# A change to a kernel

A Trainium2 kernel in Tile. Each change is traced through the code before it is run; then its result is given, and at the end why.

## The inputs

From the reference program:

~~~python
D_MODEL = 1024
BATCH = 1
SEQ = 256
DEPTH = 1
MEM_LEN = 256
EPS = 1e-6
NEG_INF = -1e30
BIG = 1e30
GLA_HEADS = 4
GLA_DK = 64
GLA_DV = 128
GLA_RANK = 16
GLA_TAU = 16.0
GLA_CHUNK = 64
NSA_HEADS = 8
NSA_KV_GROUPS = 2
NSA_HPG = NSA_HEADS // NSA_KV_GROUPS
NSA_DH = 64
CMP_BLOCK = 32
CMP_STRIDE = 16
CMP_HIDDEN = 128
SLC_BLOCK = 64
SLC_TOPK = 16
WINDOW = 512
Q_BLOCK = 128
REL_BUCKETS = 32
REL_MAX_DIST = 2048
XA_HEADS = 4
XA_DH = D_MODEL // XA_HEADS
PEER_HEADS = 8
PEER_NKEYS = 128
PEER_EXPERTS = PEER_NKEYS * PEER_NKEYS
PEER_TOPK = 16
PEER_DKEY = 128
PEER_TOKEN_CHUNK = 128
IN_SIZES = (GLA_HEADS * GLA_DK, GLA_HEADS * GLA_DK, GLA_HEADS * GLA_DV, GLA_HEADS * GLA_DV, GLA_RANK,
            NSA_HEADS * NSA_DH,
            NSA_KV_GROUPS * NSA_DH, NSA_KV_GROUPS * NSA_DH,
            NSA_KV_GROUPS * NSA_DH, NSA_KV_GROUPS * NSA_DH,
            NSA_KV_GROUPS * NSA_DH, NSA_KV_GROUPS * NSA_DH,
            NSA_HEADS * 3)
IN_COLS = sum(IN_SIZES)
def setup_inputs(seed=0):
    out = dict(first_inputs(seed))
    for name, value in second_inputs(seed + 1).items():
        if name != "x":
            out[name + "_2"] = value
    return out
def setup_inputs(seed=0):
    import zlib
    import numpy as np
    out = dict(_drawn_inputs(seed))
    spreads = {}
    factors = {'cmp_pos_k': 3.948,
     'norm_xattn': 5.137,
     'norm_mem': 4.408,
     'norm_mix_g_2': 4.223,
     'hgrn_lb_logits_2': 7.907,
     'hgrn_norm_g_2': 21.767,
     'hyena_conv_b_2': 27.736,
     'filt_b1_2': 7.199,
     'filt_freq1_2': 8.0,
     'filt_b2_2': 5.998,
     'filt_freq2_2': 27.942,
     'filt_decay_2': 4.368,
     'norm_ffn_g_2': 31.128,
     'norm_final_g_2': 22.975,
     'norm_ffn': 4.978}
    for name, (base, spread) in spreads.items():
        noise = np.random.default_rng([zlib.crc32(name.encode()), seed]).standard_normal(out[name].shape)
        drawn = base * np.exp(spread * noise) if base else spread * noise
        out[name] = jnp.asarray(drawn.astype(out[name].dtype))
    for name, factor in factors.items():
        out[name] = (out[name] * factor).astype(out[name].dtype)
    return out
~~~

## The kernel

This version passes the check below. Parts that the changes do not touch are left out, as marked.

~~~python
import math
from contextlib import ExitStack
import numpy as np
import concourse.bacc as _bacc
import concourse.bass as bass
import concourse.tile as tile
from concourse import mybir
from concourse.bass_utils import run_bass_kernel_spmd
F32 = mybir.dt.float32
F32R = mybir.dt.float32r
BF = mybir.dt.bfloat16
I32 = mybir.dt.int32
U32 = mybir.dt.uint32
# ... lines 14 to 16 left out
PSUM = bass.MemoryType.PSUM
DRAM = bass.MemoryType.DRAM
T = 256
D = 1024
P = 128
EPS = 1e-6
NEG = -1e30
NBANK = {"lin": 3, "bank": 4, "aux": 1}
LEVELS = (1, 2, 4, 8, 16, 32, 64)
def _wt(w):
    k, n = w.shape
    return w.reshape(k // P, P, n // P, P).transpose(2, 1, 0, 3).reshape(n // P, P, -1)
def _wk(w):
    k, n = w.shape
    return w.reshape(4, 2, P, n // 512, 512).transpose(3, 0, 2, 1, 4).reshape(n // 512, 4, P, 1024)
def _col(v):
    return np.ascontiguousarray(v.reshape(-1, P).T)
def _bucket(dist):
    n = np.maximum(dist, 0)
    nf = np.maximum(n, 1).astype(np.float32)
    lr = np.log(nf / np.float32(16)) / np.float32(math.log(2048 / 16))
    large = np.minimum(16 + (lr * np.float32(16)).astype(np.int32), 31)
    return np.where(n < 16, n, large)
# ... lines 40 to 46 stand in the diff
        mk[:, li] = (s[:, None] // (2 * m) == s // (2 * m)) & (s[:, None] // m != s // m)
    c["masks"] = mk.reshape(P, -1)
    t = np.arange(T)
    end = np.arange(15) * 16 + 31
    c["cmask"] = np.any(t[:, None] >= end[None, :], axis=1).astype(np.float32).reshape(2, P).T
    hp = np.arange(P) // 32
    c["blk"] = (hp[:, None] == np.arange(4)[None, :]).astype(np.float32)
    f = np.arange(256)
    ang = 2 * np.pi / 512 * ((t[:, None] * f[None, :]) % 512)
    nyq = np.where(t % 2 == 0, 1.0, -1.0)
    fc, fs = np.cos(ang), np.sin(ang)
    fcz, fsu = fc[:, :P].copy(), fs[:, :P].copy()
    fcz[:, 0] = nyq
    fsu[:, 0] = nyq
    c["dft"] = np.concatenate([fc, fs, fsu, fcz], 1).astype(np.float32).reshape(2, P, 768).transpose(1, 0, 2)
# ... lines 62 to 66 left out
    c["idft"] = np.concatenate([ic, isn], 0).astype(np.float32).reshape(4, P, T).transpose(1, 0, 2)
    pos = np.arange(T, dtype=np.float32)
    tn = pos / np.float32(255)
    bands = np.linspace(1e-4, 15, 16, dtype=np.float32)
    a = (np.float32(2.0 * math.pi / T) * pos)[:, None] * bands[None, :]
    c["feat"] = np.concatenate([tn[:, None], np.cos(a), -np.sin(a)], 1).astype(np.float32).T
    c["negt"] = -tn.reshape(2, P).T
    return c
def _layout(i):
    o = {k: np.ascontiguousarray(v) for k, v in _constants().items()}
    a = {k: np.asarray(v) for k, v in i.items()}
    o["x"] = a["x"].reshape(2, P, D).transpose(1, 0, 2)
    o["mem"] = a["mem"].reshape(2, P, D).transpose(1, 0, 2)
    w = a["w_in"][0]
    offs = np.cumsum([0, 256, 256, 512, 512, 16, 512, 128, 128, 128, 128, 128, 128, 24])
    gq, gk, gv, gr, glr, nq, kc, vc, ks, vs, kw, vw, ng = [w[:, offs[n]:offs[n + 1]] for n in range(13)]
    nqp = nq.reshape(D, 2, 4, 64).transpose(0, 2, 1, 3).reshape(D, 512)
    o["w1t"] = _wt(np.concatenate([gq, gk, nqp, kc, vc, ks, kw], 1))
    o["w1glr"] = glr.reshape(8, P, 16).transpose(1, 0, 2).reshape(P, P)
    o["w1k"] = _wk(np.concatenate([gv, gr], 1))
    o["w1v"] = np.concatenate([vs, vw, ng], 1).reshape(4, 2, P, 280).transpose(0, 2, 1, 3).reshape(4, P, 560)
    o["gw2"] = a["gla_gate_w2"][0]
    o["gb"] = _col(a["gla_gate_b"][0])
    o["gon"] = a["gla_out_norm"][0].reshape(P, 1)
    for n in ("k", "v"):
        pos = a["cmp_pos_" + n][0].reshape(16, 2, 64).transpose(1, 2, 0).reshape(P, 16)
        o["cpos_" + n] = pos
        o["cw1_" + n] = a[f"cmp_{n}_w1"][0].reshape(16, P, P).transpose(1, 0, 2).reshape(P, 2048)
    w2 = a["cmp_k_w2"][0]
    o["cw2_k"] = np.concatenate([w2, w2], 1)
    o["cw2_v"] = a["cmp_v_w2"][0]
    rb = a["rel_bias"]
    tl = np.arange(P)
    dist = tl[:, None] + P - np.arange(256)[None, :]
    bt = rb[_bucket(dist)].transpose(0, 2, 1).copy()
    bt[np.broadcast_to((dist < 0)[:, None, :], bt.shape)] = np.float32(NEG)
    o["btab"] = bt.reshape(P, 8 * 256)
    t = np.arange(T)
    dc = t[:, None] - (np.arange(15) * 16 + 31)[None, :]
    ct = rb[_bucket(dc)].transpose(0, 2, 1).copy()
    ct[np.broadcast_to((dc < 0)[:, None, :], ct.shape)] = np.float32(NEG)
    o["ctab"] = ct.reshape(2, P, 8 * 15).transpose(1, 0, 2).reshape(P, 240)
# ... lines 109 to 117 left out
    o["nfin"] = np.broadcast_to(a["norm_final"], (P, D))
    o["nfin2"] = np.broadcast_to(a["norm_final_g_2"], (P, D))
    def dn(x):
        return x.reshape(P, P, 8, P).transpose(1, 3, 2, 0).reshape(P, P, 1024)
    def up(x):
        return x.reshape(P, P, 1024).transpose(1, 0, 2)
    o["p1_dn"] = dn(a["peer_down"][0])
    o["p1_up"] = up(a["peer_up"][0])
    o["p2_dn"] = dn(a["peer_u_2"][0])
    o["p2_up"] = up(a["peer_v_2"][0])
    w = a["w_in_2"][0]
    q, zf, zb, inp, og, hy, ga = np.split(w, [1024, 2048, 3072, 4096, 5120, 8192], axis=1)
# ... lines 130 to 132 left out
    o["hng"] = a["hgrn_norm_g_2"][0].reshape(P, 1)
# ... lines 134 to 136 left out
    o["fw3"] = a["filt_w3_2"][0].reshape(64, 2, 4, 256).transpose(2, 0, 1, 3).reshape(4, 64, 512)
    o["fcol"] = np.stack([a[n][0] for n in ("filt_b1_2", "filt_freq1_2", "filt_b2_2", "filt_freq2_2")], 1)
    fd = a["filt_decay_2"][0].reshape(2, 4, 256).transpose(1, 0, 2).reshape(4, 1, 512)
    o["fdec"] = np.broadcast_to(fd, (4, P, 512))
# ... lines 141 to 144 left out
    o["p2_wq"] = _wt(a["peer_w_q_2"][0])
    o["p2_sk"] = a["peer_subkeys_2"][0].transpose(3, 0, 1, 2).reshape(P, 2048)
# ... lines 147 to 151 left out
def _merge(*parts):
    parts = list(parts)
    while parts:
        for p in list(parts):
            if next(p, _END) is _END:
# ... lines 157 to 159 left out
def _run(it):
    for _ in it:
        pass
def _interleave(main, side, ratio):
    acc = 0.0
    for _ in main:
        acc += ratio
        while acc >= 1.0:
            acc -= 1.0
            if next(side, _END) is _END:
                acc = -1e9
    for _ in side:
        pass
class _Kernel:
    def __init__(self, tc, ctx, A):
        self.tc, self.nc, self.A = tc, tc.nc, A
        e = ctx.enter_context
        self.pc = e(tc.tile_pool(name="const", bufs=1))
        self.px = e(tc.tile_pool(name="xs", bufs=1))
        self.pw = e(tc.tile_pool(name="w", bufs=1))
        self.ps = e(tc.tile_pool(name="ps", bufs=1, space=PSUM))
        self.dr = e(tc.tile_pool(name="dr", bufs=1, space=DRAM))
        self.small = e(tc.tile_pool(name="small", bufs=4))
        self.alt = 0
# ... lines 184 to 189 stand in the diff
            n *= s
        t = self.ps.tile([P, 512], F32, name=tag, tag=tag, bufs=NBANK[tag])
        v = t[0:shape[0], 0:n]
        if len(shape) == 3:
            v = v.rearrange("p (a b) -> p a b", a=shape[1])
        elif len(shape) == 4:
            v = v.rearrange("p (a b c) -> p a b c", a=shape[1], b=shape[2])
        return v
    def const(self, name, shape, dtype=F32, pool=None):
        t = (pool or self.pc).tile(list(shape), dtype, name=name)
        self.after(self.nc.sync.dma_start(t, self.A[name]).ins, self.first)
        return t
    def load(self, src, n):
        wf = self.pw.tile([P, 1024], F32, name="wf", tag="wf", bufs=4)
# ... lines 204 to 213 stand in the diff
        with self.tc.high_priority(offset=1):
            wh = self.pw.tile([P, 1024], F32R, name="wh", tag="wh", bufs=3)
            hi = self.hi = nc.scalar.copy(wh[:, :n], wf[:, :n]).ins
            wl = self.pw.tile([P, 1024], F32R, name="wl", tag="wl", bufs=3)
            self.ahead += 1
            if 2 <= self.ahead <= 3:
                pool_lo = True
            eng = nc.gpsimd if pool_lo else nc.vector
            lo = eng.tensor_tensor(out=wl[:, :n], in0=wf[:, :n], in1=wh[:, :n].bitcast(F32), op=ALU.subtract).ins
            if not pool_lo:
                self.los.append(lo)
            if self.ahead == 3:
                self.after(hi, self.scaled[0])
                self.after(lo, self.scaled[1])
        return wh, wl
    def copy(self, out, in_):
        self.alt ^= 1
        if self.alt:
            self.nc.scalar.copy(out, in_)
        else:
            self.nc.vector.tensor_copy(out, in_)
    def mm3(self, out, a, b, start, stop):
# ... lines 236 to 238 left out
        self.mm = mm(out, a[1], b[0], start=False, stop=stop).ins
    def lin_t(self, w, tiles, x, evac):
        for nt in tiles:
            wh, wl = self.stream(w[nt])
            wh = wh.rearrange("p (c n) -> p c n", c=8)
            wl = wl.rearrange("p (c n) -> p c n", c=8)
            o = self.bank([P, T], "lin")
            for c in range(8):
                self.mm3(o, (wh[:, c], wl[:, c]), (x[0][:, c], x[1][:, c]), c == 0, c == 7)
            evac(nt, o)
            yield nt
    def lin_k(self, w, blocks, x, evac, n=512, pieces=range(4)):
        for nb in blocks:
            o = [self.bank([P, n], "lin") for _ in range(2)]
            for cp in pieces:
                wh, wl = self.stream(w[nb, cp], 2 * n)
                for t in range(2):
                    s = slice(t * P, t * P + P)
                    for c2 in range(2):
                        c = cp * 2 + c2
                        cs = slice(c2 * n, c2 * n + n)
                        self.mm3(o[t], (x[0][:, c, s], x[1][:, c, s]), (wh[:, cs], wl[:, cs]),
# ... lines 261 to 264 left out
    def rstd(self, ss, n, width):
        nc = self.nc
        r = self.small.tile([P, width], F32, name="rstd", tag="rstd%d" % width)
        nc.vector.tensor_scalar(r, ss, 1.0 / n, EPS, op0=ALU.mult, op1=ALU.add)
        self.pow = nc.gpsimd.tensor_tensor(r, r, self.mhalf[:, 0:1].to_broadcast([P, width]), op=ALU.pow).ins
        return r
    def square(self, x, ss, dve=False):
        scr = self.bank([P, 512], "lin")
# ... lines 273 to 276 left out
    def norm_rows(self, h, xn, urgent):
        nc = self.nc
        hv, xv = (y.rearrange("p t (a d) -> p t a d", a=2) for y in (h, xn))
        ss = [self.small.tile([P, 2], F32, name="ss", tag="ss") for _ in range(2)]
        for k in range(2):
            for t in range(2):
                self.square(hv[:, t, k], ss[t][:, k:k + 1], k == 0 and t == 1)
        r = [self.rstd_of(ss[t]) for t in range(2)]
        for t, k in ((0, 0), (0, 1), (1, 0)):
            nc.vector.tensor_scalar(xv[:, t, k], hv[:, t, k], r[t], None, op0=ALU.mult)
        nc.scalar.mul(xv[:, 1, 1], hv[:, 1, 1], r[1])
        self.ahead = 0 if urgent else 9
        return xn
    def rstd_of(self, ss):
        self.nc.vector.tensor_tensor(out=ss[:, 0:1], in0=ss[:, 0:1], in1=ss[:, 1:2], op=ALU.add)
        return self.rstd(ss[:, 0:1], D, 1)
    def to_cols(self, src, dst, chunks, gain=None, c0=0):
        nc = self.nc
        banks = [self.bank([P, 2, T]) for _ in chunks[::2]]
        for t in range(2):
            for n, c in enumerate(chunks):
                b = banks[n // 2][:, n % 2]
                nc.tensor.transpose(b[:, t * P:(t + 1) * P], src[:, t, (c - c0) * P:(c - c0 + 1) * P], self.ident)
                if t == 1:
                    self.split(dst, c, b, gain(c) if gain else None)
    def split(self, dst, c, src, gain=None):
        nc = self.nc
        if gain is None:
            nc.scalar.copy(dst[0][:, c], src)
            nc.vector.tensor_tensor(out=dst[1][:, c], in0=src, in1=dst[0][:, c].bitcast(F32), op=ALU.subtract)
        else:
            i = nc.scalar.activation(dst[0][:, c], src, AF.Identity, scale=gain).ins
            if c == 5:
                self.scaled = i, self.pow
            nc.vector.scalar_tensor_tensor(out=dst[1][:, c], in0=src, scalar=gain, in1=dst[0][:, c].bitcast(F32),
                                           op0=ALU.mult, op1=ALU.subtract)
    def cols(self, tag, pool=None):
        p = pool or self.px
        return (p.tile([P, 8, T], F32R, name=tag + "h", tag=tag + "h"), p.tile([P, 8, T], F32R, name=tag + "l", tag=tag + "l"))
    def norm_cols(self, h, gi, dst, pool, xn=None, urgent=False):
        xn = pool.tile([P, 2, D], F32, name="xn", tag="xn", bufs=1) if xn is None else xn
        self.norm_rows(h, xn, urgent)
        dst = dst or self.cols("xc")
        self.to_cols(xn, dst, range(8), lambda c: self.gains[:, gi * 8 + c:gi * 8 + c + 1])
        return dst
    def setup(self):
# ... lines 323 to 332 stand in the diff
    def sin_of(self, pool, src, b, fr, name):
        nc = self.nc
        x = pool.tile([64, T], F32, name=name + "x")
        nc.vector.tensor_scalar(x, src, b, fr, op0=ALU.add, op1=ALU.mult)
        n = pool.tile([64, T], F32, name="sn")
        mg = 12582912.0
        nc.vector.tensor_scalar(n, x, float(1.0 / (2 * math.pi)), mg, op0=ALU.mult, op1=ALU.add)
        nc.vector.tensor_scalar(n, n, mg, None, op0=ALU.subtract)
        c1 = 6.28125
        c2 = float(np.float32(math.floor((2 * math.pi - c1) * 2 ** 22) / 2 ** 22))
        c3 = float(np.float32(2 * math.pi - c1 - c2))
        for cc in (c1, c2, c3):
            nc.vector.scalar_tensor_tensor(out=x, in0=n, scalar=-cc, in1=x, op0=ALU.mult, op1=ALU.add)
# ... lines 346 to 349 left out
    def parts(self, pool, src, shape, name):
        nc = self.nc
        dst = [pool.tile(shape, F32R, name=name + y) for y in "hl"]
        for k in range(shape[1]):
            f = self.load(src[:, k], shape[2])[:, :shape[2]]
            nc.scalar.copy(dst[0][:, k], f)
            nc.vector.tensor_tensor(out=dst[1][:, k], in0=f, in1=dst[0][:, k].bitcast(F32), op=ALU.subtract)
        return dst
# ... lines 358 to 362 left out
    def filter_net(self, pool):
        nc = self.nc
        feat = self.const("feat", [33, T], pool=pool)
        fw1 = self.const("fw1", [33, 64], pool=pool)
        fw2 = self.const("fw2", [64, 64], pool=pool)
        fcol = self.const("fcol", [64, 4], pool=pool)
        o = self.bank([64, T], "aux")
        nc.tensor.matmul(o, fw1, feat, start=True, stop=True)
        h1 = self.sin_of(pool, o, fcol[:, 0:1], fcol[:, 1:2], "s1")
        o = self.bank([64, T], "aux")
        nc.tensor.matmul(o, fw2, h1, start=True, stop=True)
        return self.sin_of(pool, o, fcol[:, 2:3], fcol[:, 3:4], "s2")
    def filters(self, pool, h2):
        nc = self.nc
        self.kspec = self.dr.tile([P, 5, D], F32, name="kspec")
        negt = self.const("negt", [P, 2], pool=pool)
        m = self.dft_parts(pool)
        yield
        for n in range(4):
# ... lines 382 to 389 left out
            for t in range(2):
                fl = pool.tile([P, 512], F32, name="fl", bufs=2)
                nc.scalar.activation(fl, dec, AF.Exp, scale=negt[:, t:t + 1])
                o = self.bank([P, 512], "aux")
# ... lines 394 to 397 left out
                for x, op in ((0, ALU.add), (1, ALU.subtract)):
# ... lines 399 to 418 left out
    def block1_mix(self, mkT, mc, hm, pf):
        nc, A, tc = self.nc, self.A, self.tc
        with ExitStack() as st:
            pool = lambda name, bufs=1: st.enter_context(tc.tile_pool(name=name, bufs=bufs))
            p, pn = pool("b1"), pool("nsa")
            with tc.tile_pool(name="b1n", bufs=1) as px:
# ... lines 425 to 429 left out
            with tc.tile_pool(name="gla", bufs=1) as pg, tc.tile_pool(name="glaw", bufs=2) as pw:
                with tc.tile_pool(name="cmp", bufs=1) as pc:
# ... lines 432 to 438 left out
            with tc.tile_pool(name="filt", bufs=1) as pf:
# ... lines 440 to 443 left out
        nc, A = self.nc, self.A
# ... lines 445 to 482 left out
            nc.vector.tensor_copy(z["gT"][:, nt], o)
# ... lines 484 to 488 left out
        nc, A = self.nc, self.A
# ... lines 490 to 522 left out
    def gla_scores(self, pw, z):
        nc = self.nc
        Pp, Sp, gT, AT, AT01, masks = (z[n] for n in ("la", "sp", "gT", "AT", "AT01", "masks"))
        qT, kT = gT[:, 0:2], gT[:, 2:4]
# ... lines 527 to 574 left out
    def compress(self, p, pc, z):
# ... lines 576 to 584 left out
        hv = p.tile([P, 2, 4, 32], F32, name="hv")
        nc.vector.memset(hv, 0.0)
        for n, name in enumerate(("k", "v")):
# ... lines 588 to 597 left out
            for g in range(2):
                for half in range(2):
                    v = sh[:, g, half * 16:half * 16 + 240].rearrange("p (n j w) -> p w j n", w=2, j=8)[:, 0]
                    js = slice(half * 8, half * 8 + 8)
# ... lines 602 to 650 left out
    def nsa(self, p, pw, z, cat):
        nc = self.nc
        nqT, kvT, vv, btab = z["nqT"], z["kvT"], z["vv"], z["btab"]
        for cc in range(4):
# ... lines 655 to 657 left out
            for br in range(2):
                kT = kvT[gr, 2 + br]
                prs = []
                for i in range(2):
# ... lines 662 to 674 left out
                    gt = vv[:, i, 256:280].rearrange("p (h b) -> p h b", b=3)[:, 2 * cc:2 * cc + 2, 1 + br]
# ... lines 676 to 678 left out
                for i in range(2):
                    for x in range(2):
                        nc.tensor.transpose(b0[:, x, i * P:i * P + P], prs[i][:, x, 0:P], self.ident)
                        if i:
                            nc.tensor.transpose(b1[:, x], prs[i][:, x, P:T], self.ident)
                t0 = pw.tile([P, 2, T], F32, name="PT0", bufs=4)
                t1 = pw.tile([P, 2, P], F32, name="PT1", bufs=4)
                nc.scalar.copy(t0, b0)
                self.copy(t1, b1)
                PT.append((t0, t1))
                yield
            o = self.bank([P, T])
            nc.tensor.matmul(o, z["vb"][:, g, hp:hp + 2].rearrange("p a d -> p (a d)"), z["pcT"][:, g],
                             start=True, stop=False)
            for x in range(2):
                r = slice(x * 64, x * 64 + 64)
                for br in range(2):
                    vs = slice(br * P + g * 64, br * P + g * 64 + 64)
# ... lines 697 to 700 left out
    def mem_k(self, mc, mkT, tiles):
        yield from self.lin_t(self.A["xa_wk"], tiles, mc, lambda nt, o: self.copy(mkT[:, nt], o))
    def mem_v(self, mc, mv):
        yield from self.lin_k(self.A["xa_wv"], range(2), mc,
                              lambda nb, t, o: self.copy(mv[:, t, nb * 512:nb * 512 + 512], o))
    def cross(self, mkT, mv, mem_k, mem_v):
        nc, A, tc = self.nc, self.A, self.tc
        with tc.tile_pool(name="xa", bufs=2) as pw, tc.tile_pool(name="xa1", bufs=1) as p:
            x = self.norm_cols(self.h, 1, None, pw, urgent=True)
            _run(mem_k)
            qT = p.tile([P, 8, T], F32, name="xqT")
            _run(self.lin_t(A["xa_wq"], range(8), x, lambda nt, o: nc.scalar.mul(qT[:, nt], o, 1.0 / 16)))
            PT = p.tile([P, 2, 4, T], F32, name="xPT")
            prs = []
            for i in range(2):
                s = slice(i * P, i * P + P)
# ... lines 717 to 719 left out
                for h0 in range(0, 4, 2):
                    o = self.bank([P, 2, T])
                    for x2 in range(2):
                        for c in range(2):
                            ch = (h0 + x2) * 2 + c
                            nc.tensor.matmul(o[:, x2], qT[:, ch, s], mkT[:, ch], start=c == 0, stop=c == 1)
                    nc.vector.tensor_reduce(out=mx[:, h0:h0 + 2], in_=o, axis=AX.X, op=ALU.max, negate=True)
# ... lines 727 to 730 left out
                nc.vector.tensor_tensor(out=pr, in0=pr, in1=sm[:, :, None].to_broadcast([P, 4, T]), op=ALU.mult)
                prs.append(pr)
            cat = self.cols("xcat", p)
            next(mem_v)
            for i in range(2):
                s = slice(i * P, i * P + P)
                for h0 in range(0, 4, 2):
                    b = self.bank([P, 2, 2, P])
                    for m in range(2):
                        for x2 in range(2):
                            nc.tensor.transpose(b[:, m, x2], prs[i][:, h0 + x2, m * P:m * P + P], self.ident)
                    self.copy(PT[:, :, h0:h0 + 2, s], b)
            for h in range(4):
                if h == 2:
                    _run(mem_v)
                for c in range(2):
                    o = self.bank([P, T])
                    vs = slice(h * 256 + c * P, h * 256 + c * P + P)
                    for m in range(2):
# ... lines 750 to 759 stand in the diff
                o = self.bank([P, 4, P])
                hps = [b4 // 2 * 8 + b4 % 2 + 2 * x for x in range(4)]
                for x, hp in enumerate(hps):
                    if split_tiles:
                        nc.tensor.matmul(o[:, x], qT[:, hp, i * P:i * P + P], sk[:, hp], start=True, stop=True)
                    else:
                        h, pp = divmod(hp, 2)
                        r = slice(pp * 64, pp * 64 + 64)
                        nc.tensor.matmul(o[:, x], qT[r, h, i * P:i * P + P], sk[r, h], start=True, stop=True)
                nc.scalar.copy(s_sb[:, hps[0]:hps[0] + 7:2], o)
            yield 1
            v = pool.tile([P, 16, 16], F32, name="v16")
            ix = pool.tile([P, 16, 16], U32, name="ix16")
# ... lines 773 to 780 left out
            ixf = pool.tile([P, 16, 16], BF, name="ixf")
# ... lines 782 to 784 left out
            nc.vector.tensor_tensor(out=cand, in0=va[:, :, 0, :, None].to_broadcast([P, 8, 16, 16]),
                                    in1=va[:, :, 1, None, :].to_broadcast([P, 8, 16, 16]), op=ALU.add)
            yield 1
            ts = pool.tile([P, 8, 16], F32, name="ts")
            pos = pool.tile([P, 8, 16], U32, name="pos")
            for h in range(8):
                s = cand[:, h].rearrange("p a b -> p (a b)")
                nc.vector.max(ts[:, h, 0:8], s)
                nc.vector.max_index(pos[:, h, 0:8], ts[:, h, 0:8], s)
                nc.vector.match_replace(s, ts[:, h, 0:8], s, -3e38)
# ... lines 795 to 803 stand in the diff
                    self.after(nc.scalar.activation(g, g, AF.Exp).ins, self.hi)
                pu = pool.tile([P, 8, 16], U32, name="pu")
                if w == 0:
                    nc.vector.tensor_scalar(pu, pos, 4, None, op0=ALU.logical_shift_right)
                else:
                    nc.vector.tensor_scalar(pu, pos, 15, None, op0=ALU.bitwise_and)
                pf = pool.tile([P, 8, 16], BF, name="pf")
                nc.vector.tensor_copy(pf, pu)
                eq = pool.tile([P, 8, 16, 16], BF, name="eq")
                for h0 in range(0, 8, 4):
                    hs = slice(h0, h0 + 4)
                    n = 4 * 16
                    nc.vector.tensor_tensor(out=eq[:, hs].rearrange("p h k a -> p (h k) a"),
                                            in0=pf[:, hs].rearrange("p h k -> p (h k)")[:, :, None].to_broadcast([P, n, 16]),
                                            in1=io16[:, None, :].to_broadcast([P, n, 16]), op=ALU.is_equal)
                    nc.vector.tensor_tensor(out=eq[:, hs], in0=eq[:, hs],
                                            in1=ixv[:, hs, w, None, :].to_broadcast([P, 4, 16, 16]), op=ALU.mult)
                    yield 1
                    nc.vector.tensor_reduce(out=fin[:, w, hs], in_=eq[:, hs], axis=AX.X, op=ALU.add)
                    yield 1
            sm = pool.tile([P, 8], F32, name="gsm")
# ... lines 825 to 905 stand in the diff
                s = slice(t * P, t * P + P)
                for n in range(2):
                    ns = slice(n * 512, n * 512 + 512)
                    for j, w2, a2 in pieces:
                        self.mm3(acc[t][n], [y[:, s] for y in a2], [y[:, ns] for y in w2], j == 0, j == P - 1)
            yield 1
    def paced(self, it, lag):
        while True:
            with self.tc.issue_after(self.los[-1 - lag]):
                v = next(it, _END)
# ... lines 916 to 952 stand in the diff
        with tc.tile_pool(name="b2", bufs=1) as p:
            z = {"mg": p.tile([P, 8, T], F32, name="mg")}
            yc = self.cols("yc", p)
            with tc.tile_pool(name="hgA", bufs=1) as pa:
                self.hgrn_head(pa, z)
                with tc.tile_pool(name="hys", bufs=1) as pq, tc.tile_pool(name="hyw", bufs=2) as pw:
                    _run(self.hyena_in(pq, pw, x, z))
                    _interleave(self.hyena(pq, pw, z, yc), self.hgrn_in(pa, x, z, 0), 1.5)
                with tc.tile_pool(name="hgB", bufs=1) as pb, tc.tile_pool(name="hgw", bufs=2) as pw:
# ... lines 962 to 964 left out
                    z["masks"] = self.const("masks", [P, 7, P], I32, pool=pb)
                    def evac_k(nb, t, o):
                        s = slice((nb % 2) * 512, (nb % 2) * 512 + 512)
                        if nb < 2:
                            self.copy(z["v"][:, t, s], o)
# ... lines 970 to 973 left out
                    _interleave(self.hgrn_scores(pb, pw, z, 0),
                                _chain(self.hgrn_in(pa, x, z, 1), self.lin_k(A["w2k"], range(2), x, evac_k)), 1.0)
                    _interleave(self.hgrn_scores(pb, pw, z, 1),
# ... lines 977 to 979 left out
                    gates = self.lin_t(A["w2t"], range(48, 56), x,
                                       lambda nt, o: nc.scalar.activation(z["sg"][:, nt - 48], o, AF.Sigmoid))
                    _interleave(self.hgrn_out(pw, z, oc), gates, 2.0)
                    def prod(nt, o):
                        t = pw.tile([P, T], F32, name="yb", tag="yb")
                        nc.vector.tensor_tensor(out=t, in0=o, in1=z["sg"][:, nt], op=ALU.mult)
                        nc.gpsimd.tensor_tensor(out=z["mg"][:, nt], in0=z["mg"][:, nt], in1=t, op=ALU.add)
                    _run(self.lin_t(A["w_branch_a_2"], range(8), oc, prod))
# ... lines 988 to 990 left out
            _run(self.lin_k(A["w_out_2"], range(2), mc, self.residual))
    def gated(self, w, cols, g0, x, z, pw):
        nc = self.nc
        sg = {}
        def gate(nt, o):
            sg[0] = pw.tile([P, T], F32, name="sg", tag="sg")
            nc.scalar.activation(sg[0], o, AF.Sigmoid)
        def prod(nt, o):
            nc.vector.tensor_tensor(out=z["mg"][:, nt], in0=o, in1=sg[0], op=ALU.mult)
        for nt in range(8):
            yield from self.lin_t(self.A["w2t"], [g0 + nt], x, gate)
            yield from self.lin_t(w, [nt], cols, prod)
    def hgrn_head(self, p, z):
        nc = self.nc
        lbl = self.const("lbl", [P, 2, 8], pool=p)
        z["hng"] = self.const("hng", [P, 1], pool=p)
# ... lines 1007 to 1010 left out
        nc.vector.tensor_tensor(out=lbl, in0=lbl, in1=mx[:, None, :].to_broadcast([P, 2, 8]), op=ALU.subtract)
        nc.scalar.activation(lbl, lbl, AF.Exp)
        nc.vector.tensor_tensor(out=mx, in0=lbl[:, 0], in1=lbl[:, 1], op=ALU.add)
        nc.vector.reciprocal(mx, mx)
        nc.vector.tensor_tensor(out=lb, in0=lbl[:, 0], in1=mx, op=ALU.mult)
        nc.vector.tensor_scalar(om, lb, -1.0, 1.0, op0=ALU.mult, op1=ALU.add)
# ... lines 1017 to 1042 left out
            o_tok = pw.tile([P, 2, 512], F32, name="hot", tag="ks", bufs=1)
# ... lines 1044 to 1063 left out
    def hgrn_scores(self, p, pw, z, hg):
# ... lines 1065 to 1067 left out
        Q0, f, A, B = z["Q0", hg], (z["f0", hg], z["f1", hg]), z["Ka", hg], z["Kb", hg]
# ... lines 1069 to 1110 left out
        for d in range(2):
            b = self.bank([P, 4, P])
            s0, t0 = (slice(0, P), slice(P, T)) if d == 0 else (slice(P, T), slice(0, P))
# ... lines 1114 to 1117 left out
    def hyena_in(self, p, pw, x, z):
# ... lines 1119 to 1132 left out
        def evac(nt, o):
# ... lines 1134 to 1136 left out
            dst = z["x0"][:, n] if n < 8 else pw.tile([P, T], F32, name="hx1" if n < 16 else "hvv")
# ... lines 1138 to 1147 left out
        order = [n for c in range(8) for n in (32 + c, 40 + c)] + list(range(24, 32))
        yield from self.lin_t(self.A["w2t"], order, x, evac)
    def hyena(self, p, pw, z, yc):
        nc = self.nc
        m, (imh, iml), uT = z["dft"], z["idft"], z["uT"]
        for n in range(4):
            ns = slice(n * T, n * T + T)
            Y = [pw.tile([P, 4, T], F32R, name="Y%d" % y, bufs=1) for y in range(2)]
            for ft in range(2):
# ... lines 1157 to 1162 left out
                self.dft(m, slice(sf, sf + P), uT, ns, us[:, 1])
                for part, (a, ka, b, kb, op) in enumerate(((0, 0, 1, 2, ALU.add), (1, 1, 0, 2, ALU.subtract))):
# ... lines 1165 to 1170 left out
                    nc.scalar.copy(Y[0][:, sl], y)
                    nc.vector.tensor_tensor(out=Y[1][:, sl], in0=y, in1=Y[0][:, sl].bitcast(F32), op=ALU.subtract)
                yield
            for c in range(n * 2, n * 2 + 2):
                o = self.bank([P, T])
                cs = slice((c - n * 2) * P, (c - n * 2) * P + P)
# ... lines 1177 to 1182 left out
    def between(self, h, acc, g, y, xn):
        nc = self.nc
        hv, yv, xv = (u.rearrange("p t (a d) -> p t a d", a=2) for u in (h, y, xn))
        r1 = []
        for t in range(2):
            sh, sy = [self.small.tile([P, 2], F32, name="ss" + n, tag="ss" + n) for n in "hy"]
            for k in range(2):
                nc.vector.tensor_tensor(out=hv[:, t, k], in0=acc[t][k], in1=hv[:, t, k], op=ALU.add)
                self.square(hv[:, t, k], sh[:, k:k + 1])
                nc.vector.tensor_tensor(out=yv[:, t, k], in0=hv[:, t, k], in1=g[:, k * 512:k * 512 + 512], op=ALU.mult)
                self.square(yv[:, t, k], sy[:, k:k + 1])
            for q in (sh, sy):
                nc.vector.tensor_tensor(out=q[:, 0:1], in0=q[:, 0:1], in1=q[:, 1:2], op=ALU.add)
            nc.vector.tensor_scalar(sh[:, 0:1], sh[:, 0:1], 1.0 / D, EPS, op0=ALU.mult, op1=ALU.add)
            nc.vector.tensor_scalar(sh[:, 1:2], sh[:, 0:1], EPS, None, op0=ALU.mult)
            nc.vector.scalar_tensor_tensor(out=sy[:, 0:1], in0=sy[:, 0:1], scalar=1.0 / D, in1=sh[:, 1:2],
                                           op0=ALU.mult, op1=ALU.add)
# ... lines 1200 to 1202 left out
            nc.scalar.mul(xv[:, t, 1], yv[:, t, 1], sy[:, 0:1])
            r1.append(sh)
        for t in range(2):
            nc.vector.tensor_scalar(y[:, t], y[:, t], r1[t][:, 0:1], None, op0=ALU.mult)
    def finish(self, h, acc, g):
        nc = self.nc
        for t in range(2):
            ss = self.small.tile([P, 2], F32, name="ss", tag="ss")
            hs = [h[:, t, k * 512:k * 512 + 512] for k in range(2)]
            for k in range(2):
                nc.vector.tensor_tensor(out=hs[k], in0=acc[t][k], in1=hs[k], op=ALU.add)
                self.square(hs[k], ss[:, k:k + 1])
                nc.vector.tensor_tensor(out=hs[k], in0=hs[k], in1=g[:, k * 512:k * 512 + 512], op=ALU.mult)
            r = self.rstd_of(ss)
            nc.vector.tensor_scalar(hs[0], hs[0], r, None, op0=ALU.mult)
            nc.scalar.mul(hs[1], hs[1], r)
            for k in range(2):
                nc.sync.dma_start(self.A["out"][t * P:(t + 1) * P, k * 512:k * 512 + 512], hs[k])
    def peer_in(self, gi):
        self.nc.sync.dma_start(self.hsave, self.h)
        with self.tc.tile_pool(name="pxn", bufs=1) as xp:
            return self.norm_cols(self.h, gi, None, xp, urgent=True)
    def build(self):
        tc = self.tc
        with tc.tile_pool(name="h1", bufs=1) as ph:
            self.h = ph.tile([P, 2, D], F32, name="hin")
            for t in range(2):
# ... lines 1230 to 1235 stand in the diff
                self.after(self.nc.sync.dma_start(hm, self.A["mem"]).ins, dx)
                mc = self.cols("mc", p)
                self.block1_mix(mkT, mc, hm, p)
# ... lines 1239 to 1245 stand in the diff
                xn = pn.tile([P, 2, D], F32, name="xn")
                self.between(h, acc, g, self.h, xn)
                x = self.cols("xc")
# ... lines 1249 to 1255 stand in the diff
            _Kernel(tc, ctx, A).build()
def kernel(**inputs):
    ins = _layout(inputs)
    nc = _bacc.Bacc("TRN2", target_bir_lowering=False, num_devices=1)
    A, arrays = {}, {}
    for n, a in ins.items():
        t = nc.dram_tensor(f"in_{n}_dram", a.shape, mybir.dt.from_np(a.dtype), kind="ExternalInput")
        A[n] = t.ap()
        arrays[f"in_{n}_dram"] = a
    A["out"] = nc.dram_tensor("out_0_dram", (T, D), F32, kind="ExternalOutput").ap()
# ... lines 1266 to 1269 left out
    return np.asarray(r.results[0]["out_0_dram"]).reshape(1, T, D)
~~~

## The check

Each version is built for the chip and then run in the instruction-level simulator with its race detector on. The run must end, and the outputs must be finite and agree with the reference within bounds. A version can fail by a data race, a semaphore race, a deadlock, NaN or inf, wrong values, a read of memory that it has not written, or a refusal by the build. The simulator fills memory that was never written with NaN and refuses most reads of bytes that still belong to an earlier tile. Tile gives a tile its slot at its first write; tiles of one tag take their slots in the order in which the code first writes them, while other ready work may be reordered; a deadlock over slots is found when the kernel is built.

## Change 1, to the kernel above

~~~diff
--- before.py
+++ after.py
@@ -40,7 +40,8 @@
 def _constants():
     c = {}
     c["ident"] = np.eye(P, dtype=np.float32)
-    c["iota"] = np.broadcast_to(np.arange(P, dtype=np.float32), (P, P))
+    c["iota"] = np.broadcast_to(np.arange(16, dtype=np.float32), (P, 16))
+    c["tcol"] = np.arange(T, dtype=np.float32).reshape(2, P).T
     s = np.arange(P)
     mk = np.zeros((P, 7, P), np.int32)
     for li, m in enumerate(LEVELS):
@@ -184,6 +185,8 @@
         self.last = None
         self.ahead = 3
         self.los = []
+        self.blank, self.every, self.loads = iter(()), 1, 0
+        self.heads = {}
     def bank(self, shape, tag="bank"):
         n = 1
         for s in shape[1:]:
@@ -204,10 +207,27 @@
         d = self.nc.sync.dma_start(wf[:, :n], src).ins
         self.after(d, self.last or self.first)
         self.last = d
+        self.loads += 1
+        if self.loads % self.every == 0:
+            next(self.blank, None)
         return wf
+    def grid(self, name, every):
+        G = self.dr.tile([P * P * T, 1], F32, name=name)
+        v = G.rearrange("(j p t) o -> p j (t o)", p=P, t=T)
+        def blanks():
+            for j in range(0, P, 4):
+                d = self.nc.sync.dma_start(v[:, j:j + 4], self.zero[:, None, :].to_broadcast([P, 4, T])).ins
+                self.after(d, self.last)
+                self.last = d
+                yield j
+        self.blank, self.every, self.loads = blanks(), every, 0
+        return G, v
     def after(self, b, a):
         self.tc.add_manual_dep(b, a.name, mybir.DependencyInfo(mybir.DependencyClass.NoSync,
                                mybir.DependencyReason.DATA), reason="order")
+    def behind(self, b, a):
+        self.tc.add_manual_dep(b, a.name, mybir.DependencyInfo(mybir.DependencyClass.Sync,
+                               mybir.DependencyReason.DATA), reason="data")
     def stream(self, src, n=1024, pool_lo=False):
         nc = self.nc
         wf = self.load(src, n)
@@ -323,10 +343,13 @@
         nc = self.nc
         self.ident = self.const("ident", [P, P])
         self.gains = self.const("gains", [P, 48])
-        self.iota4 = self.pc.tile([P, P, 4], BF, name="iota4")
+        self.io16 = self.pc.tile([P, 16], BF, name="io16")
         with self.tc.tile_pool(name="iota", bufs=1) as p:
-            iota = self.const("iota", [P, P], pool=p)
-            nc.vector.tensor_copy(self.iota4, iota[:, :, None].to_broadcast([P, P, 4]))
+            iota = self.const("iota", [P, 16], pool=p)
+            nc.vector.tensor_copy(self.io16, iota)
+        self.tcol = self.const("tcol", [P, 2])
+        self.zero = self.pc.tile([P, T], F32, name="zero")
+        nc.gpsimd.memset(self.zero, 0.0)
         self.mhalf = self.pc.tile([P, 1], F32, name="mhalf")
         nc.vector.memset(self.mhalf, -0.5)
         self.hsave = self.dr.tile([P, 2, D], F32, name="hsave")
@@ -750,10 +773,9 @@
                         nc.tensor.matmul(o, mv[:, m, vs], PT[:, m, h], start=m == 0, stop=m == 1)
                     self.split(cat, h * 2 + c, o)
             _run(self.lin_k(A["xa_wo"], range(2), cat, self.residual))
-    def routing(self, pool, qT, sk, split_tiles, res):
-        nc = self.nc
-        iT, jT, gT = res
-        io16 = self.iota4[:, 0:16, 0]
+    def routing(self, pool, keep, qT, sk, split_tiles, G):
+        nc = self.nc
+        io16 = self.io16
         for i in range(2):
             s_sb = pool.tile([P, 16, P], F32, name="ssb", bufs=2)
             for b4 in range(4):
@@ -795,9 +817,9 @@
                 nc.vector.max(ts[:, h, 8:16], s)
                 nc.vector.max_index(pos[:, h, 8:16], ts[:, h, 8:16], s)
                 yield 1
-            fin = pool.tile([P, 3, 8, 16], F32, name="fin")
+            fin = pool.tile([P, 2, 8, 16], F32, name="fin")
             ixv = ixf.rearrange("p (h w) a -> p h w a", w=2)
-            g = fin[:, 2]
+            g = keep.tile([P, 8, 16], F32, name="gate%d" % i)
             nc.vector.tensor_tensor(out=g, in0=ts, in1=ts[:, :, 0:1].to_broadcast([P, 8, 16]), op=ALU.subtract)
             for w in range(2):
                 if w == 1:
@@ -825,81 +847,64 @@
             nc.vector.tensor_reduce(out=sm, in_=g, axis=AX.X, op=ALU.add)
             nc.vector.reciprocal(sm, sm)
             nc.vector.tensor_tensor(out=g, in0=g, in1=sm[:, :, None].to_broadcast([P, 8, 16]), op=ALU.mult)
-            b = self.bank([P, 3, P])
-            for w in range(3):
-                nc.tensor.transpose(b[:, w], fin[:, w].rearrange("p h k -> p (h k)"), self.ident)
-            s = slice(i * P, i * P + P)
-            for w, dst in enumerate((iT, jT)):
-                nc.vector.tensor_copy(dst[:, s], b[:, w])
-            g = b[:, 2]
-            for n in range(3):
-                nc.vector.tensor_copy(gT[n][:, s], g)
-                if n < 2:
-                    rest = pool.tile([P, P], F32, name="grest%d" % n)
-                    nc.vector.tensor_tensor(out=rest, in0=g, in1=gT[n][:, s], op=ALU.subtract)
-                    g = rest
+            row, at = fin[:, 0].rearrange("p h k -> p (h k)"), keep.tile([P, P], U32, name="at%d" % i)
+            nc.vector.tensor_scalar(row, row, float(T), self.tcol[:, i:i + 1], op0=ALU.mult, op1=ALU.add)
+            nc.vector.scalar_tensor_tensor(out=at, in0=fin[:, 1].rearrange("p h k -> p (h k)"), scalar=float(P * T),
+                                           in1=row, op0=ALU.mult, op1=ALU.add)
             yield 1
-    def gate(self, H, res, oh, at):
-        nc = self.nc
-        iT, jT, gT = res
-        def hot(t0):
-            e, a, *c = [oh.tile([P, P, 4], BF, name="oh%d" % n) for n in range(5)]
-            row = lambda y: y[:, None, t0:t0 + 4].to_broadcast([P, P, 4])
-            nc.vector.tensor_tensor(out=e, in0=self.iota4, in1=row(jT), op=ALU.is_equal)
-            nc.vector.tensor_tensor(out=a, in0=self.iota4, in1=row(iT), op=ALU.is_equal)
-            for n in range(3):
-                if n < 2:
-                    nc.vector.tensor_tensor(out=c[n], in0=e, in1=row(gT[n]), op=ALU.mult)
-                else:
-                    for x in range(4):
-                        nc.scalar.mul(c[n][:, :, x], e[:, :, x], gT[n][:, t0 + x:t0 + x + 1])
-            return a, c
-        nxt = hot(0)
-        for t0 in range(0, T, 4):
-            a, c = nxt
-            if t0 + 4 < T:
-                nxt = hot(t0 + 4)
-            b = self.bank([P, 4, P])
-            for x in range(4):
-                for n in range(3):
-                    nc.tensor.matmul(b[:, x], a[:, :, x], c[n][:, :, x], start=n == 0, stop=n == 2)
-            for half in range(2):
-                j0, n = half * 64, min(max(at[0] - half * 64, 0), 64)
-                hv = H[half][:, :, t0:t0 + 4].rearrange("p j t -> p t j")
-                if n > 0:
-                    nc.vector.tensor_tensor(out=hv[:, :, :n], in0=b[:, :, j0:j0 + n], in1=hv[:, :, :n], op=ALU.mult)
-                if n < 64:
-                    nc.scalar.copy(hv[:, :, n:], b[:, :, j0 + n:j0 + 64])
-            at[1] = t0 + 4
+            self.scatter(G, i, at, g.rearrange("p h k -> p (h k)"))
             yield 1
-    def down(self, w, js, x, H, pool, at):
+    def scatter(self, G, i, at, g):
+        tc = self.tc
+        heads = self.heads[G.name, i] = [[]]
+        for h in range(8):
+            wait, new = heads[-1], []
+            for q in range(h * 16, h * 16 + 16):
+                d = self.nc.gpsimd.indirect_dma_start(G[:, :], bass.IndirectOffsetOnAxis(ap=at[:, q:q + 1], axis=0),
+                                                      g[:, q:q + 1], None, compute_op=ALU.add).ins
+                tc.declare_no_dep(d, group=G.name, keep=wait, reason="other elements")
+                for p in wait:
+                    self.behind(d, p)
+                tc.add_to_no_dep_group(G.name, d)
+                new.append(d)
+            heads.append(new)
+    def down(self, w, js, x, H):
         nc = self.nc
         for j in js:
-            wh, wl = self.stream(w[j], pool_lo=j < 64 and j % 2 == 1)
+            wh, wl = self.stream(w[j])
             wh = wh.rearrange("p (c n) -> p c n", c=8)
             wl = wl.rearrange("p (c n) -> p c n", c=8)
             o = self.bank([P, T], "lin")
             for c in range(8):
                 self.mm3(o, (wh[:, c], wl[:, c]), (x[0][:, c], x[1][:, c]), c == 0, c == 7)
-            hj, t = H[j // 64][:, j % 64], at[1]
-            if t > 0:
-                g = pool.tile([P, T], F32, name="act", tag="ah")
-                nc.scalar.activation(g[:, :t], o[:, :t], AF.Gelu_apprx_tanh)
-                nc.vector.tensor_tensor(out=hj[:, :t], in0=g[:, :t], in1=hj[:, :t], op=ALU.mult)
-            if t < T:
-                nc.scalar.activation(hj[:, t:], o[:, t:], AF.Gelu_apprx_tanh)
-            at[0] = j + 1
+            nc.scalar.activation(H[j // 64][:, j % 64], o, AF.Gelu_apprx_tanh)
             yield 1
-    def halves(self, hj, pool, tag, pool_lo):
+    def halves(self, hj, g, pool, tag, pool_lo):
+        self.nc.vector.tensor_tensor(out=hj, in0=hj, in1=g, op=ALU.mult)
         ah = pool.tile([P, T], F32R, name="ah", tag=tag)
         self.nc.scalar.copy(ah, hj)
         al = pool_lo.tile([P, T], F32R, name="al")
         self.nc.vector.tensor_tensor(out=al, in0=hj, in1=ah.bitcast(F32), op=ALU.subtract)
         return ah, al
-    def up(self, w, H, pool, acc, first):
+    def gates(self, name, v, j, pool):
+        g = pool.tile([P, 4, T], F32, name="gt")
+        d = self.nc.sync.dma_start(g, v[:, j:j + 4]).ins
+        if j == 0:
+            for i in range(2):
+                for p in self.heads[name, i][-1]:
+                    self.behind(d, p)
+        self.after(d, self.last)
+        self.last = d
+        return g
+    def up(self, w, H, name, v, pool, acc, first):
+        gt = {0: first[1]}
         def piece(j):
             w2 = self.stream(w[j])
-            return j, w2, first if j == 0 else self.halves(H[j // 64][:, j % 64], pool, "ah", pool)
+            if j % 4 == 0 and j + 4 < P:
+                gt[j // 4 + 1] = self.gates(name, v, j + 4, pool)
+            if j == 0:
+                return j, w2, first[0]
+            return j, w2, self.halves(H[j // 64][:, j % 64], gt[j // 4][:, j % 4], pool, "ah", pool)
         for js in [(j,) for j in range(P - 2)] + [(P - 2, P - 1)]:
             pieces = [piece(j) for j in js]
             for t in range(2):
@@ -916,37 +921,37 @@
             if v is _END:
                 return
             yield v
-    def peer(self, x, wq, nq, skname, dn, up, gain):
+    def peer(self, x, wq, nq, skname, dn, up, gain, G, ahead=None):
         nc, A, tc = self.nc, self.A, self.tc
+        G, v = G
         with ExitStack() as st:
             e = st.enter_context
             pi = e(tc.tile_pool(name="pidx", bufs=1))
-            oh = e(tc.tile_pool(name="poh", bufs=2))
             pa = e(tc.tile_pool(name="pact", bufs=2))
             ha = e(tc.tile_pool(name="pha", bufs=1))
-            iT, jT, *gT = [pi.tile([P, T], F32 if n == "g2" else BF, name=n)
-                           for n in ("iT", "jT", "g0", "g1", "g2")]
-            res = (iT, jT, gT)
             H = [ha.tile([P, 64, T], F32, name="Ha")]
-            at = [0, 0]
             with tc.tile_pool(name="prt", bufs=1) as rp:
                 sk = rp.tile([P, nq, P], F32, name="sk")
                 nc.sync.dma_start(sk, A[skname])
                 qT = rp.tile([P, nq, T], F32, name="qT")
                 for _ in self.lin_t(A[wq], range(nq), x, lambda nt, o: self.copy(qT[:, nt], o)):
                     pass
-                _interleave(self.down(A[dn], range(64), x, H, pa, at), self.paced(self.routing(rp, qT, sk, nq == 16, res), 1), 1.2)
+                if ahead:
+                    ahead()
+                _interleave(self.down(A[dn], range(64), x, H),
+                            self.paced(self.routing(rp, pi, qT, sk, nq == 16, G), 1), 1.2)
             hb = e(tc.tile_pool(name="phb", bufs=1))
             H.append(hb.tile([P, 64, T], F32, name="Hb"))
-            _interleave(self.down(A[dn], range(64, P - 2), x, H, pa, at), self.gate(H, res, oh, at), 1.02)
-            first = self.halves(H[0][:, 0], pi, "g2", pa)
-            _run(self.down(A[dn], range(P - 2, P), x, H, pa, at))
+            _run(self.down(A[dn], range(64, P - 2), x, H))
+            g0 = self.gates(G.name, v, 0, pa)
+            first = self.halves(H[0][:, 0], g0[:, 0], pi, "a0", pa), g0
+            _run(self.down(A[dn], range(P - 2, P), x, H))
             acc = [[self.bank([P, 512]) for _ in range(2)] for _ in range(2)]
             h = self.px.tile([P, 2, D], F32, name="hres", tag="xch")
             nc.sync.dma_start(h, self.hsave)
             g = self.px.tile([P, D], F32, name="gfin", tag="xcl")
             nc.sync.dma_start(g, A[gain])
-            _run(self.up(A[up], H, pa, acc, first))
+            _run(self.up(A[up], H, G.name, v, pa, acc, first))
         return h, acc, g
     def block2_mix(self, x):
         nc, A, tc = self.nc, self.A, self.tc
@@ -1230,6 +1235,7 @@
                 dx = self.nc.sync.dma_start(self.h[:, t], self.A["x"][:, t]).ins
             self.first = dx
             self.setup()
+            G = [self.grid("gates1", 2)]
             with tc.tile_pool(name="xap", bufs=1) as p:
                 mkT = p.tile([P, 8, T], F32, name="mkT")
                 hm = p.tile([P, 2, D], F32, name="hm", tag="mv")
@@ -1239,7 +1245,9 @@
                 mv = p.tile([P, 2, D], F32, name="mv", tag="mv")
                 self.cross(mkT, mv, self.mem_k(mc, mkT, range(6, 8)), self.mem_v(mc, mv))
             x = self.peer_in(3)
-        h, acc, g = self.peer(x, "p1_wq", 8, "p1_sk", "p1_dn", "p1_up", "nfin")
+        _run(self.blank)
+        h, acc, g = self.peer(x, "p1_wq", 8, "p1_sk", "p1_dn", "p1_up", "nfin", G[0],
+                              lambda: G.append(self.grid("gates2", 3)))
         with tc.tile_pool(name="h2", bufs=1) as ph:
             self.h = ph.tile([P, 2, D], F32, name="hmid")
             with tc.tile_pool(name="b2n", bufs=1) as pn:
@@ -1249,7 +1257,7 @@
                 self.to_cols(xn, x, range(8), lambda c: self.gains[:, 32 + c:33 + c])
             self.block2_mix(x)
             x = self.peer_in(5)
-        self.finish(*self.peer(x, "p2_wq", 16, "p2_sk", "p2_dn", "p2_up", "nfin2"))
+        self.finish(*self.peer(x, "p2_wq", 16, "p2_sk", "p2_dn", "p2_up", "nfin2", G[1]))
 def _build(nc, A):
     with tile.TileContext(nc) as tc:
         with ExitStack() as ctx:
~~~

### Trace

**Step 1. The hunks, in order.**
- `_constants`: `iota` becomes [128,16]; new `tcol` is [128,2] with `tcol[p,i] = 128*i + p`.
- `__init__`: `blank`, `every`, `loads`, `heads`.
- `load`: every `every`-th call steps a generator of zeroing DMAs. `grid` makes a DRAM tile [4194304,1] and a view `v` [P, j, T]. `behind` adds a Sync edge.
- `setup`: `io16` replaces `iota4`; `tcol` and `zero` [128,256] are added.
- `routing`: gates and addresses go to `keep` tiles `gate0/1` and `at0/1`. The transposes into a PSUM bank are gone.
- `scatter`: 128 accumulating indirect DMAs per token half.
- `down`: writes plain GELU to H. `gate` is removed. `halves` multiplies by the gate. `gates` loads 4 j's into `gt`. `up` prefetches.
- `peer` and `build`: pool `poh` is removed; `gates1` and `gates2` are passed in.

**Step 2. Do address and view agree?** `row` becomes `fin0*256 + tcol`, and `at = fin1*32768 + row`. The view `"(j p t) o -> p j (t o)"` puts (p,j,t) at `j*32768 + p*256 + t`. `dn` reshapes expert e into (e//128, e%128) and transposes so that `w[j]` has e//128 as its output column, hence the partition of H. `fin[:,0]` comes from `w == 0`, the first subkey, as `iT` did. The maximum is 127*32768 + 127*256 + 255 = 4194303, which is in bounds and below 2^24, so the fp32 arithmetic of VectorE is exact and so is the write to U32. For i=1, p=5, `tcol` gives 133, the right token. Closed.

**Step 3. Operand legality.** `tensor_scalar` takes an immediate 256.0 and a fp32 [P,1] pointer; `scalar_tensor_tensor` takes an immediate and two SBUF tensors starting at partition 0. Both write SBUF. The in-place `row` has identical input and output. The accumulate is on `nc.gpsimd`, which the Trainium skill's DMA page requires (SWDGE only). Source and destination are both fp32. The zeroing DMA repeats its source with step 0, which that page allows; its destination names each element once. Closed.

**Step 4. Are two adds to one element ever in flight together?** The DMA page warns that an accumulate beside another access of the same bytes loses a write, and that an index repeated in one DMA keeps one addend.
- Within one DMA, partition p has its own t, so the 128 addresses differ.
- Within one head, 16 distinct positions of `cand` come from distinct pairs of subkey ranks, so 16 distinct experts. `match_replace` removes the first eight before the second `max`.
- Across heads the same expert can appear. Head 1 has `wait = heads[-1]`, the 16 DMAs of head 0, and each of its DMAs gets `self.behind(d, p)` for all 16. Head 4 waits on head 3, head 7 on head 6, so the chain is complete.
- Head 0 starts with `[[]]`; its wait list is empty. For i=1 this leaves it unordered with i=0, but i=0 uses t 0..127 and i=1 uses t 128..255, so bytes differ.

The list order is right: `heads.append(new)` comes after all 16.

**Step 5. Could the completion counts be met by other DMAs?** Sixteen DMAs run over 8 software-DMA processors, about two each. A wait for a whole head needs the latest tick on each processor, a sum that includes every earlier increment. No DMA of head h+1 is issued before that wait. DMAs of i=1 head 0 may overlap i=0 head 7, but the first wait in i=1 covers both, and the reader waits on both last heads. No early pass is found in the printed lines.

**Step 6. Are zeros in place before the adds?** `blanks` issues 32 DMAs, j = 0,4,...,124, each covering its own contiguous 131072 elements. For `gates1` any rest is issued by `_run(self.blank)` before `peer`. For `gates2`, `every = 3` needs 96 loads; `down` and `up` of the first PEER make 256. So all are traced long before the second routing. They are not members of the no-dep group, since only scatters reach `add_to_no_dep_group`, so the tracked write-after-write edge should stay. Whether the group call keeps that edge for each later member is not printed. Even if only the first scatter held it, the blanks precede the whole `wq` projection and the routing on the load queue. `self.zero` is set by a tracked memset. `self.last` is non-None at every blank, because `load` sets it first. Closed, with the builder call as a remainder.

**Step 7. Does the reader see finished sums?** `gates` with j=0 adds Sync edges to `heads[name, i][-1]` for i=0 and 1; the chain of step 4 makes these cover all 256 scatters. Both entries exist, since the routing is drained by `_interleave` before. The key is `G.name` in both places. Reads for j=4 and later are on the same issuing queue and carry `self.after(d, self.last)`; the queue cannot issue them before the j=0 read has passed its semaphore wait. A wait on the issuer is what is needed here, not completion order of the reads.

**Step 8. Do the `gt` slots and load order form a cycle?** There are two slots. `g0` takes one. Piece 0 loads j=4..7 into the other. Piece 4 loads j=8..11, which needs `g0` free; its last reader is the multiply of piece 3, traced earlier. Piece 120 loads 124..127; at piece 124, `j + 4 < P` is false. Loads behind the j=8 read wait for piece 3, whose weights and gates were loaded ahead of it. The j=0 read delays the weights of 126 and 127 until the scatters end; the scatters depend on routing and on the zeroing DMAs, which need no later load. No cycle.

**Step 9. Values in H.** `down` writes all 256 columns of every j; j<64 to `Ha`, the rest to `Hb`. `halves` multiplies each j once: j=0 in `first`, which `up` returns as `first[0]`, and the others in `piece`. H times gate equals the old product. Unselected experts get a written 0 times a finite GELU. `g` in `keep` is final before `scatter` is called, and `gate%d`/`at%d` are separate tags, so i=1 does not overwrite i=0.

**Step 10. Space and names.** `pidx` was 4*512 + 1024 = 3072 bytes and is now 4*512 + 1024 = 3072. `poh` freed 10240; `gt` adds 2*4096 = 8192. Constants change from 1024 to about 1064, plus padding. The routing pool shrinks. The total falls. `io16` is [P,16] and is indexed `[:, None, :]`, legal. PSUM use only falls.

**Step 11. The `los` and `paced` change.** All `down` lows except the early ones now run on VectorE, so `self.los` has entries. `issue_after` touches only instructions of the VectorE queue, not the 128 Pool DMAs. No wait is lost with the removed `gate` block; it had only tracked edges.

**Step 12. Weighing.** No fault follows from the printed lines. The riskiest access is the add by different heads to one element of G, closed by `self.behind(d, p)` over the previous head's 16 DMAs. The remaining doubt is how the group calls treat edges to the blanks, and how the race detector sees unordered scatters into one DRAM tile. The forecast is a pass.

Verdict before the run: it passes the check (chance of passing: 75 in 100).

### Result

The version passed the check. It also gave the right result on a Trainium2 chip.

## Why change 1 passed

A near version failed with a data race:

~~~text
RaceCondition: Single-core race (core 0)
READ(gates1_97) without proper synchronization with prior op WRITE(gates1_97) that updates DMASW6_49 to 96, but this READ only waited on DMASW6_49 >= 80. Both are SDMA packets (numbered per (queue, engine) ring, over the whole run, in the order their producers registered them): prior is packet #46 on SWDGE queue 0 (qPoolDynamic) engine 10; current is packet #49 on SWDGE queue 0 (qPoolDynamic) engine 10: same ring (engine 10), but no packet from #46 up to (not including) #49 carries DMB, and a bit on the later packet itself orders nothing before it. Remedy: DMB on the earlier packet (or one bet [cut]
[cut]
~~~

From that version to this one:

~~~diff
--- before.py
+++ after.py
@@ -857,20 +857,16 @@
     def scatter(self, G, i, at, g):
         tc = self.tc
-        heads = self.heads[G.name, i] = []
-        for q in range(P):
-            d = self.nc.gpsimd.indirect_dma_start(G[:, :], bass.IndirectOffsetOnAxis(ap=at[:, q:q + 1], axis=0),
-                                                  g[:, q:q + 1], None, compute_op=ALU.add).ins
-            if q % 16 == 0:
-                heads.append([])
-            tc.declare_no_dep(d, group=G.name, reason="other elements, or behind a wait of this queue for them")
-            tc.add_to_no_dep_group(G.name, d)
-            if q % 16:
-                self.after(d, heads[-1][-1])
-            else:
-                for p in heads[-2] if q else ():
+        heads = self.heads[G.name, i] = [[]]
+        for h in range(8):
+            wait, new = heads[-1], []
+            for q in range(h * 16, h * 16 + 16):
+                d = self.nc.gpsimd.indirect_dma_start(G[:, :], bass.IndirectOffsetOnAxis(ap=at[:, q:q + 1], axis=0),
+                                                      g[:, q:q + 1], None, compute_op=ALU.add).ins
+                tc.declare_no_dep(d, group=G.name, keep=wait, reason="other elements")
+                for p in wait:
                     self.behind(d, p)
-                if not q and i:
-                    self.after(d, self.heads[G.name, 0][-1][-1])
-            heads[-1].append(d)
+                tc.add_to_no_dep_group(G.name, d)
+                new.append(d)
+            heads.append(new)
     def down(self, w, js, x, H):
         nc = self.nc
~~~

The place that could break most easily is the accumulate onto one element of G by two heads. The skill's DMA page says that an accumulate reads its destination and writes later, and that one queue or engine does not order a DMA's read or write after an earlier DMA's write; only a wait on the earlier one's completion semaphore does. Here every DMA of heads 1 to 7 has that wait: `for p in wait:` with `self.behind(d, p)` over all 16 DMAs of the previous head, and `keep=wait` names the same list. Inside a head the 16 experts differ, and the two halves hold different tokens.

In the near version only the first DMA of a head (`q % 16 == 0`) had the Sync edges. The other 15 had `self.after(d, heads[-1][-1])`, a NoSync edge behind the DMA just before. The message reports a READ of gates1 that waited for `DMASW6_49 >= 80` while the earlier WRITE brings it to 96, on one ring with no DMB between. If packets count the scatters from 0, #46 is in head 2 and #49 is the second DMA of head 3, one without its own Sync edges; that pair is likely, not named. The DMA page puts waits on the issuing sequencer, so an inherited wait might look enough; the message does not credit one to this READ. Why is not shown.

The trace in hindsight. Step 4 decided it: Sync edges from each of a head's 16 DMAs to the previous head's 16.

Step 11 is false in "except the early ones": `norm_rows` sets `self.ahead` to 0 and the `wq` projection streams 8 or 16 tiles first, so it is at least 9 at the first `down` stream and all 128 lows run on VectorE.

Step 7 covers the reads from j=4 on by a wait inherited on the queue. The result shows no race there, not which edge orders them.

Steps 5 and 6 rested on unprinted builder behaviour: tick waits, and the group's edges to the blanks. In step 6 the fallback took queue position for completion. The pass settles those doubts for this version's check; the chip result was right.

To carry over. When accumulating DMAs to shared elements are taken out of dependency tracking, check that the Sync edges between them are kept (here with `keep=wait`), so that those edges, directly or through an unbroken chain of them as from head to head here, reach every earlier DMA that can touch the same element.
